# A change to a kernel

A Trainium2 kernel in raw Bass. Each change is traced through the code before it is run; then its result is given, and at the end why.

## The inputs

From the reference program:

~~~python
D_MODEL = 1024
BATCH = 1
SEQ = 256
DEPTH = 4
N_MIXERS = 3
HEAD_DIM = 64
PLE_DIM = 256
D_FF = 4 * D_MODEL
NORM_EPS = 1e-6
NEG_INF = -1e30
Q_BLOCK = 128
REL_BUCKETS = 32
REL_MAX_DIST = 128
REL_HEADS = D_MODEL // HEAD_DIM
DA_HEADS = D_MODEL // (2 * HEAD_DIM)
DA_IN = 3 * D_MODEL
NSA_HEADS = D_MODEL // HEAD_DIM
NSA_KV_GROUPS = 4
NSA_GROUP_SIZE = NSA_HEADS // NSA_KV_GROUPS
NSA_CMP_LEN = 32
NSA_CMP_STRIDE = 16
NSA_CMP_HIDDEN = 256
NSA_SEL_LEN = 64
NSA_TOP_N = 16
NSA_WINDOW = 512
NSA_Q_CHUNK = 64
NSA_FORCE_SCORE = 1e4
NSA_KV_DIM = NSA_KV_GROUPS * HEAD_DIM
NSA_IN = NSA_HEADS * HEAD_DIM + 6 * NSA_KV_DIM + 3 * NSA_HEADS
FOX_HEADS = D_MODEL // HEAD_DIM
FOX_IN = 3 * D_MODEL + FOX_HEADS
N_DA = (DEPTH + 2) // 3
N_NSA = (DEPTH + 1) // 3
N_FOX = DEPTH // 3
DEPTH_2 = 2
D_FF_2 = 2816
SSD_EXPAND = 2
SSD_D_INNER = SSD_EXPAND * D_MODEL
SSD_HEAD_DIM = 64
SSD_HEADS = SSD_D_INNER // SSD_HEAD_DIM
SSD_GROUPS = 4
SSD_HPG = SSD_HEADS // SSD_GROUPS
def setup_inputs(seed=0):
    out = dict(first_inputs(seed))
    for name, value in second_inputs(seed + 1).items():
        if name != "x":
            out[name + "_2"] = value
    return out
def setup_inputs(seed=0):
    import zlib
    import numpy as np
    out = dict(_drawn_inputs(seed))
    spreads = {}
    factors = {'da_subln': 2.905,
     'ln_ffn1_2': 8.0,
     'ln_mix_2': 7.162,
     'conv_b_2': 30.361,
     'd_skip_2': 28.112,
     'ssd_norm_2': 39.371,
     'q_lora_norm_2': 8.0,
     'kv_lora_norm_2': 8.0,
     'q_norm_2': 8.0,
     'k_norm_2': 8.0,
     'ln_ffn2_2': 8.0}
    for name, (base, spread) in spreads.items():
        noise = np.random.default_rng([zlib.crc32(name.encode()), seed]).standard_normal(out[name].shape)
        drawn = base * np.exp(spread * noise) if base else spread * noise
        out[name] = __import__('jax').numpy.asarray(drawn.astype(out[name].dtype))
    for name, factor in factors.items():
        out[name] = (out[name] * factor).astype(out[name].dtype)
    return out
~~~

## The kernel

This version passes the check below. Parts that the changes do not touch are left out, as marked.

~~~python
import math
from contextlib import ExitStack, contextmanager
import numpy as np
import concourse.bass as bass
from concourse import mybir
from concourse.alu_op_type import AluOpType as ALU
F32 = mybir.dt.float32
F32R = mybir.dt.float32r
I32 = mybir.dt.int32
ACT = mybir.ActivationFunctionType
AX = mybir.AxisListType
P = 128
D = 1024
S = 256
# ... lines 15 to 30 left out
class Track:
    def __init__(self, eng):
        self.eng, self.n, self.per, self.i, self.last = eng, {}, {}, None, None
        self.m = 0
    def adds(self, s, k=1):
        self.n[s] = self.n.get(s, 0) + k
        self.last = s
        return k
    def skip(self, s, k=1):
        self.n[s] = self.n.get(s, 0) + k
    def sofar(self, s, back=0):
        v = self.n.get(s, 0) - back
        if self.i is not None and self.per.get(s, 0):
            return self.i * self.per[s] + v
        return v
    def next(self, s, k=1):
        self.skip(s, k)
        return self.sofar(s)
    def seen(self, s, back=0):
        if self.n.get(s, 0) - back <= 0 and self.i is not None:
            raise ValueError(f"{s.name}: the first turn would wait for nothing")
        return self.n.get(s, 0) - back > 0
    @contextmanager
    def loop(self, turns, per):
        start = dict(self.n)
        with self.eng.Fori(0, turns) as i:
# ... lines 57 to 59 left out
        if got != {s: v for s, v in per.items() if v}:
            raise ValueError(f"a turn adds { {s.name: v for s, v in got.items()} }, stated { {s.name: v for s, v in per.items()} }")
        for s, v in per.items():
            self.n[s] = start.get(s, 0) + turns * v
# ... lines 64 to 111 left out
def build(nc, d, out, stop=None):
    ctx = ExitStack()
    with ctx:
# ... lines 115 to 122 left out
        ah, al = ahl[:, :, 0, :], ahl[:, :, 1, :]
# ... lines 124 to 133 left out
        ps = ctx.enter_context(nc.psum_tensor("ps", [P, 8, 512], F32))
# ... lines 135 to 139 left out
        s_mm = sem("s_mm")
        s_md = sem("s_md")
# ... lines 142 to 152 left out
        s_uh = sem("s_uh")
# ... lines 154 to 163 left out
        s_ol = sem("s_ol")
# ... lines 165 to 184 left out
        s_od = sem("s_od")
# ... lines 186 to 268 left out
        orow = yT[:, :, :].rearrange("p c t -> p (c t)").rearrange("p (q n) -> p q n", q=NT)
# ... lines 270 to 279 left out
        bank = lambda b: ps[:, b, :].rearrange("p (g t) -> p g t", g=2)
# ... lines 281 to 299 left out
        def sp_wide(E, w, cols, kc=DC):
# ... lines 301 to 317 left out
        def sp_glu(E, w13, w2, between=None):
# ... lines 319 to 323 left out
            for u in range(n):
# ... lines 325 to 327 left out
                if u == 4 and between is not None:
                    between(E)
        def act_hi(E):
            n = E.m
            if n >= len(sizes):
                return
            E.m += 1
            if n >= NS:
                E.eng.wait_ge(*read[n - NS])
            slot = n % NS
            E.eng.wait_ge(s_raw[slot], landed[n])
            nc.scalar.activation(wh[:, slot, 0:sizes[n]], raw[:, slot, 0:sizes[n]], ACT.Copy).then_inc(s_hi, E.adds(s_hi))
        def dve_lo(E):
            n = E.m
            if n >= len(sizes):
                return
            E.m += 1
            slot = n % NS
            E.eng.wait_ge(s_hi, n + 1)
            nc.vector.tensor_tensor(wl[:, slot, 0:sizes[n]], raw[:, slot, 0:sizes[n]], wh[:, slot, 0:sizes[n]].bitcast(F32), ALU.subtract).then_inc(s_lo, E.adds(s_lo))
# ... lines 348 to 359 left out
        def pe_T(E, xa, xb, b0, s, cols=S, kc=DC, k0=0, first=True, final=True, width=S, between=None):
            n, a, b = pe_block(E, cols, kc)
            nm = cols // P
            for m in range(nm):
                o = ps[:, b0 + m // 2, (m % 2) * S:(m % 2) * S + width]
                c = slice(m * P, (m + 1) * P)
                for k in range(kc):
                    last = mm3(o, a[:, k, c], b[:, k, c], xa[:, k0 + k], xb[:, k0 + k], first and k == 0 and m % 2 == 0, final and k == kc - 1 and m % 2 == 1)
                if m == nm - 1:
                    ends(E, n, last, s)
                elif m % 2 and final:
                    last.then_inc(s, E.adds(s))
                if between is not None:
                    between(m)
        def pe_freeing(E, b0, s):
            n, a, b = pe_block(E, S, DC)
            for k in range(DC):
                for m in range(2):
                    c = slice(m * P, (m + 1) * P)
                    last = mm3(bank(b0)[:, m, :], a[:, k, c], b[:, k, c], ah[:, k], al[:, k], k == 0 and m == 0, k == DC - 1 and m == 1)
# ... lines 380 to 382 left out
        def mm2(o, wa, wb, k, start, stop):
            both = ahl[:, k].rearrange("p a t -> p (a t)")
            if stop:
                nc.tensor.matmul(o[:, 0:S], wb, ah[:, k], start=False, stop=False)
                return nc.tensor.matmul(o, wa, both, start=False, stop=True)
            nc.tensor.matmul(o, wa, both, start=start, stop=False)
            return nc.tensor.matmul(o[:, 0:S], wb, ah[:, k], start=False, stop=False)
        def pe_wide(E, b0, s, between=None):
            n, a, b = pe_block(E, S, DC)
            for m in range(2):
                c = slice(m * P, (m + 1) * P)
                for k in range(DC):
                    last = mm2(ps[:, b0 + m, :], a[:, k, c], b[:, k, c], k, k == 0, k == DC - 1)
                    if between is not None and m == 0 and k == 3:
                        between()
                if m:
                    ends(E, n, last, s)
        def dve_halves(E, b0, dst):
            E.eng.wait_ge(s_md, E.next(s_md))
# ... lines 402 to 405 left out
        def pe_pair(E, b0, s, after=None, xa=ah, xb=al, first=True, final=True, s2=None):
            n0, a0, l0 = pe_block(E, S, DC)
            n1, a1, l1 = pe_block(E, S, DC)
            for k in range(DC):
                E.eng.wait_ge(s_ol, E.next(s_ol))
                for j, n, a, b in ((0, n0, a0, l0), (1, n1, a1, l1)):
                    for m in range(2):
                        c = slice(m * P, (m + 1) * P)
                        last = mm3(bank(b0 + j)[:, m, :], a[:, k, c], b[:, k, c], xa[:, k], xb[:, k],
                                   first and k == 0 and m == 0, final and k == DC - 1 and m == 1)
                    if k == DC - 1:
                        ends(E, n, last, s2 if j and s2 is not None else s)
                if after is not None:
                    after(k)
        def pe_rows(E, xa, xb, out, s, cols=512, kcs=(4, 4)):
# ... lines 421 to 437 left out
        def pe_sums(E, pair, pairs, b, at=0):
# ... lines 439 to 472 left out
        def act_square(E, pair, src, s=s_sq):
# ... lines 474 to 489 left out
        def act_normed(E, nch, b, oh, mid=0, hi=0):
            act_std(E, nch, b)
            for _ in range(mid):
# ... lines 493 to 496 left out
            for _ in range(hi):
                act_hi(E)
        def dve_normed(E, src, gcol, nch, b, oh, ol, mid=0, lo=0):
            dve_rstd(E)
            for _ in range(mid):
                dve_lo(E)
            E.eng.wait_ge(s_rb, E.next(s_rb))
            def low(c):
                E.eng.wait_ge(s_oh, E.next(s_oh))
                nc.vector.tensor_tensor(ol[:, c, :], tn[:, c, :], oh[:, c, :].bitcast(F32), ALU.subtract).then_inc(s_ol, E.adds(s_ol))
# ... lines 507 to 512 left out
            for _ in range(lo):
                dve_lo(E)
        def act_scaled(E, gcol, squares=True, his=(), chunks=range(DC), freed=False):
            for c in chunks:
                if freed:
                    E.eng.wait_ge(s_fr, E.next(s_fr))
                if c in his:
                    for _ in range(his[c]):
                        act_hi(E)
                E.eng.wait_ge(s_x, E.next(s_x))
                if gcol is None:
                    nc.scalar.activation(ah[:, c, :], xT[:, c, :], ACT.Copy).then_inc(s_oh, E.adds(s_oh))
                else:
                    nc.scalar.activation(ah[:, c, :], xT[:, c, :], ACT.Copy, scale=gcol(c)).then_inc(s_oh, E.adds(s_oh))
                if squares and c % 2:
                    act_square(E, c // 2, xT[:, c - 1:c + 1, :], s_qd if c < 6 else s_sq)
        def dve_scaled(E, gcol, c):
            E.eng.wait_ge(s_oh, E.next(s_oh))
            if gcol is None:
                nc.vector.tensor_tensor(al[:, c, :], xT[:, c, :], ah[:, c, :].bitcast(F32), ALU.subtract).then_inc(s_ol, E.adds(s_ol))
            else:
                nc.vector.scalar_tensor_tensor(out=al[:, c, :], in0=xT[:, c, :], scalar=gcol(c), in1=ah[:, c, :].bitcast(F32),
                                               op0=ALU.mult, op1=ALU.subtract).then_inc(s_ol, E.adds(s_ol))
        ssq = view(sm, 616, [P, NT, 2])
        def act_rows_post(E, gcol, squares, ahead):
            for _ in range(ahead):
# ... lines 539 to 545 left out
            def scaled(q):
                E.eng.wait_ge(s_yk, E.next(s_yk))
                nc.scalar.activation(orow[:, q, 0:512], ps[:, 4 + 2 * q, :], ACT.Copy, scale=r2[:, q:q + 1]).then_inc(s_ywa, E.adds(s_ywa))
# ... lines 549 to 558 left out
        def dve_rows_post(E, post, gcol, ahead):
            for _ in range(ahead):
                dve_lo(E)
            for q in range(NT):
# ... lines 563 to 567 left out
                nc.vector.tensor_scalar(orow[:, q, 512:D], ps[:, 5 + 2 * q, :], r2[:, q:q + 1], None, ALU.mult).then_inc(s_ywd, E.adds(s_ywd))
# ... lines 569 to 577 left out
        def pe_row_chunks(E, b):
            for c in (2 * b, 2 * b + 1):
                for q in range(NT):
                    o = ps[:, 6 + b % 2, (c % 2) * S + q * P:(c % 2) * S + (q + 1) * P]
                    last = nc.tensor.transpose(o, orow[:, q, c * P:(c + 1) * P], ident[:, :])
            last.then_inc(s_yt, E.adds(s_yt))
        def pe_held(n, b):
            for _ in range(n):
                nc.tensor.matmul(ps[:, b, 0:S], ah[:, 0, 0:P], ah[:, 0], start=True, stop=True)
        def pe_rows_turned(E, held=0):
# ... lines 588 to 595 left out
        def pe_outs(E, late):
            for u in range(4):
                E.eng.wait_ge(s_ol, E.next(s_ol, 2))
                blk, a, b = pe_block(E, D, 2)
                for q in range(NT):
                    if u == 0 and q == 1:
                        E.eng.wait_ge(s_od, E.sofar(s_od))
                    t = slice(q * P, (q + 1) * P)
                    for h in range(2):
                        for k in range(2):
                            w = slice(512 * h, 512 * h + 512)
                            last = mm3(ps[:, 4 + 2 * q + h, :], ah[:, 2 * u + k, t], al[:, 2 * u + k, t], a[:, k, w], b[:, k, w],
# ... lines 608 to 616 left out
        def pe_down(E, u, n, s, after=None):
# ... lines 618 to 643 left out
        def pe_mlp(E):
            back, hs0 = E.n.get(s_hr, 0), E.n.get(s_hs, 0)
            def h(u, between=None):
# ... lines 647 to 650 left out
                pe_wide(E, 2 - 2 * (u % 2), s_md, between)
# ... lines 652 to 654 left out
            pe_pair(E, 0, s_md, lambda k: pe_rows_later(E, k))
# ... lines 656 to 683 left out
        def dve_mlp(E):
# ... lines 685 to 690 left out
            for u in range(2):
                E.eng.wait_ge(s_md, E.next(s_md))
                relu(u)
            for u in range(N_MLP):
# ... lines 695 to 701 left out
                nc.vector.tensor_tensor(hl[:, u % 4], rr[:, u % 2], hh[:, u % 4].bitcast(F32), ALU.subtract).then_inc(s_hl, E.adds(s_hl))
# ... lines 703 to 717 left out
        def dve_p_rows(E):
            E.eng.wait_ge(s_pth, E.next(s_pth))
            nc.vector.tensor_tensor(pTl[:, :, :], bank(0), pT[:, :, :].bitcast(F32), ALU.subtract).then_inc(s_ptl, E.adds(s_ptl))
        def pe_ple(E):
            E.eng.wait_ge(s_ptl, E.next(s_ptl))
            n, a, b = pe_block(E, D, 2)
            for m in range(DC):
# ... lines 725 to 727 left out
                if m == DC - 1:
                    ends(E, n, last, s_md)
                elif m % 2:
                    last.then_inc(s_md, E.adds(s_md))
            pe_rows_turned(E)
            pe_pair(E, 4, s_mm, lambda k: pe_rows_later(E, k))
            E.skip(s_sg, 4)
            pe_T(E, ah, al, 6, s_mm)
            pe_freeing(E, 7, s_mm)
        def act_ple(E, gcol):
            act_hi(E)
            def gate(j):
                E.eng.wait_ge(s_mm, E.next(s_mm))
                nc.scalar.activation(sg[:, 2 * j:2 * j + 2, :], bank(4 + j), ACT.Tanh, scale=0.5).then_inc(s_sg, E.adds(s_sg))
            gate(0)
            gate(1)
            act_hi(E)
            act_hi(E)
            gate(2)
            act_hi(E)
            act_scaled(E, gcol, chunks=range(0, 4), freed=True)
            gate(3)
# ... lines 750 to 752 left out
        def dve_ple(E, gcol):
            dve_lo(E)
            def add(j):
                w = sg[:, 2 * j:2 * j + 2, :]
                E.eng.wait_ge(s_md, E.next(s_md))
# ... lines 758 to 789 left out
        def dve_fin(E):
            E.eng.wait_ge(s_xt, 4)
            for q, h, _ in ROWS:
# ... lines 793 to 795 left out
        def sp_fin(E):
            rows = out[0].rearrange("(q p) n -> q p n", p=P)
            for i, (q, h, _) in enumerate(ROWS):
# ... lines 799 to 801 left out
        def pe_glu(E, s_up, final=False):
            base, tgs, hs0 = E.n.get(s_hr, 0), E.n.get(s_tg, 0), E.n.get(s_hs, 0)
            def h(u, between=None):
                if u >= 2:
                    E.eng.wait_ge(s_hs, hs0 + 2 * u - 3)
                pe_wide(E, 2, s_md, between)
# ... lines 808 to 812 left out
                pe_wide(E, 0, s_md)
# ... lines 814 to 817 left out
            pe_pair(E, 0, s_md)
# ... lines 819 to 836 left out
            for b in range(4):
                if b == 2:
                    E.eng.wait_ge(s_ywd, E.next(s_ywd, 2))
                for c in (2 * b, 2 * b + 1):
                    for q in range(NT):
                        o = ps[:, b, (c % 2) * S + q * P:(c % 2) * S + (q + 1) * P]
                        last = nc.tensor.transpose(o, orow[:, q, c * P:(c + 1) * P], ident[:, :])
                last.then_inc(s_yt, E.adds(s_yt))
        def act_glu(E, final=False):
# ... lines 846 to 865 left out
            for q in range(NT):
                E.eng.wait_ge(s_dn, E.next(s_dn))
                nc.scalar.activation(orow[:, q, 0:512], ps[:, 4 + 2 * q, :], ACT.Copy).then_inc(s_ywa, E.adds(s_ywa))
                E.skip(s_dn)
        def dve_rows(E):
            for q in range(NT):
                E.eng.wait_ge(s_dn, E.next(s_dn, 2))
                nc.vector.tensor_copy(orow[:, q, 512:D], ps[:, 5 + 2 * q, :]).then_inc(s_ywd, E.adds(s_ywd))
        def dve_glu(E):
# ... lines 875 to 878 left out
            for u in range(N_GLU):
# ... lines 880 to 883 left out
                else:
                    E.eng.wait_ge(s_md, E.next(s_md))
                nc.vector.tensor_tensor(g, g if u else bank(0), rstd, ALU.mult).then_inc(s_tg, E.adds(s_tg))
                if u == 0:
                    E.eng.wait_ge(s_md, E.next(s_md))
# ... lines 889 to 902 left out
                nc.vector.tensor_tensor(hl[:, u % 4], g, hh[:, u % 4].bitcast(F32), ALU.subtract).then_inc(s_hl, E.adds(s_hl))
                dve_lo(E)
        def dve_added(E, scale, gcol=None, los=(0, 0, 0, 1), s=s_x, ready=s_md, b0=4):
            for b in range(4):
# ... lines 907 to 915 left out
                for _ in range(los[b]):
                    dve_lo(E)
        v4 = vv.rearrange("p q (j n) -> p q j n", n=P)
        o4 = orow.rearrange("p q (j n) -> p q j n", n=P)
# ... lines 920 to 927 left out
        LATER = tuple(s for turn in AHEAD for s in turn)
        def pe_strip(E, kind, b, m, blk, s=s_mm):
# ... lines 930 to 932 left out
            for k in range(DC):
                if kind == "v":
                    last = mm3(o, ah[:, k, c], al[:, k, c], wa[:, k, :], wb[:, k, :], m == 0 and k == 0, m == 1 and k == DC - 1)
                else:
                    last = mm3(o, wa[:, k, c], wb[:, k, c], ah[:, k], al[:, k], m == 0 and k == 0, m == 1 and k == DC - 1)
            if m:
                ends(E, n, last, s)
        def act_strip(E, kind, i, b, rooted="k"):
# ... lines 941 to 969 left out
        def pe_attention_strips(E, score, value, wide, evicted, scd, rooted="k", tail=None):
            n, e, pc, od = 8, *(E.n.get(s, 0) for s in (s_e, s_pc, s_od))
            order = FIRST + LATER
            def turn(j):
                E.eng.wait_ge(s_e, e + j + 1)
                if j:
                    E.eng.wait_ge(s_pc, pc + j)
                for c in range(2):
                    for t in range(3):
                        mm = nc.tensor.transpose(ps[:, 4 + c, t * P:(t + 1) * P], scb[:, j % 2, c, t * P:(t + 1) * P], ident[:, :])
                mm.then_inc(s_pt, E.adds(s_pt))
            def values(j):
                E.eng.wait_ge(s_pc, pc + j + 1)
                if j == n - 1:
                    E.eng.wait_ge(s_od, od + j - 1)
                elif j and j < n - 2:
                    E.eng.wait_ge(s_od, od + j)
# ... lines 987 to 1001 left out
            for j in range(n):
# ... lines 1003 to 1009 left out
                turn(j)
                if j + 2 >= n and tail is not None:
                    tail(j + 2 - n, od)
# ... lines 1013 to 1018 left out
            for s in (s_e, s_pc, s_od):
# ... lines 1020 to 1023 left out
        def act_attention(E, n, squares=False, strips=None, rooted="k", deep=16, tail=None, finish=None):
# ... lines 1025 to 1031 left out
            def probs(j):
                E.eng.wait_ge(s_pt, E.next(s_pt))
                nc.scalar.activation(ptb[j % 2][:, :, :], ps[:, 4:6, 0:384], ACT.Copy).then_inc(s_pc, E.adds(s_pc))
            def square(j):
                E.eng.wait_ge(s_od, E.next(s_od))
# ... lines 1037 to 1042 left out
            for j in range(n):
                if j < deep:
                    probs(j)
# ... lines 1046 to 1051 left out
                if j >= deep:
                    probs(j)
# ... lines 1054 to 1064 left out
            else:
                E.skip(s_od, n)
        def dve_attention(E, n, kind, table, wide=64, strips=None, deep=16, tail=None):
# ... lines 1068 to 1083 left out
            def out(j):
# ... lines 1085 to 1097 left out
                if wide == P:
                    dst = orow.rearrange("p q (j c n) -> p c q j n", c=2, n=P)[:, :, :, j % 4, :]
                else:
                    dst = orow.rearrange("p q (j c n) -> p c q j n", c=2, n=64)[:, :, :, j % 8, :]
                if kind == "da":
                    nc.vector.tensor_tensor(otmp[:, :, :, :], src, rb, ALU.mult).then_inc(s_d, E.adds(s_d))
                    E.eng.wait_ge(s_d, E.sofar(s_d))
                    nc.vector.tensor_tensor(o4[:, :, j, :], otmp[:, 0], otmp[:, 1], ALU.add).then_inc(s_od, E.adds(s_od))
                elif kind == "nsa" and j >= 8:
# ... lines 1107 to 1109 left out
                    nc.vector.tensor_tensor(dst, dst, t, ALU.add).then_inc(s_od, E.adds(s_od))
                else:
                    nc.vector.tensor_tensor(dst, src, rb, ALU.mult).then_inc(s_od, E.adds(s_od))
            scaled(0)
            for j in range(n):
# ... lines 1115 to 1128 left out
                else:
                    for _ in AHEAD[j - 1] if j else FIRST[3:]:
# ... lines 1131 to 1145 left out
        def pe_turn_bank(E, b, src):
            for c in (2 * b, 2 * b + 1):
                for q in range(NT):
                    o = ps[:, b, (c % 2) * S + q * P:(c % 2) * S + (q + 1) * P]
                    last = nc.tensor.transpose(o, src[:, q, c * P:(c + 1) * P], ident[:, :])
            last.then_inc(s_tp, E.adds(s_tp))
        def pe_turn_tail(E):
            def tail(i, od):
                E.eng.wait_ge(s_od, od + 4 + 2 * i)
                for b in ((0, 1), (2,))[i]:
                    pe_turn_bank(E, b, orow)
            def late():
                pe_turn_bank(E, 3, orow)
            return tail, late
        def act_turn(E, scale=1.0, oh=None, banks=range(4)):
            oh = ah if oh is None else oh
            for b in banks:
# ... lines 1163 to 1166 left out
                last.then_inc(s_uh, E.adds(s_uh))
        def dve_turn(E, scale=1.0, oh=None, ol=None, banks=range(4)):
            oh, ol = (ah, al) if oh is None else (oh, ol)
            for b in banks:
                E.eng.wait_ge(s_uh, E.next(s_uh))
                for c in (2 * b, 2 * b + 1):
                    sc = scale(c) if callable(scale) else scale
                    last = nc.vector.scalar_tensor_tensor(out=ol[:, c, :], in0=bank(b)[:, c % 2, :], scalar=sc, in1=oh[:, c, :].bitcast(F32),
                                                          op0=ALU.mult, op1=ALU.subtract)
                last.then_inc(s_ol, E.adds(s_ol, 2))
        xrow = orow
# ... lines 1178 to 1242 left out
        def pe_start(E):
            E.eng.wait_ge(s_g, E.next(s_g))
            for _ in range(10):
# ... lines 1246 to 1259 left out
        def pe_chunks(E, b0, s):
            n, a, b = pe_block(E, S, DC)
            for m in range(2):
                c = slice(m * P, (m + 1) * P)
                for k in range(DC):
                    if m == 0:
                        E.eng.wait_ge(s_ol, E.next(s_ol))
                    last = mm3(bank(b0)[:, m, :], a[:, k, c], b[:, k, c], ah[:, k], al[:, k], m == 0 and k == 0, m == 1 and k == DC - 1)
            ends(E, n, last, s)
        def act_start(E, gcol):
# ... lines 1270 to 1274 left out
            for c in range(DC):
                E.eng.wait_ge(s_x0, c // 2 + 1)
                nc.scalar.activation(ah[:, c, :], xT[:, c, :], ACT.Copy, scale=gcol(c)).then_inc(s_oh, E.adds(s_oh))
# ... lines 1278 to 1289 left out
        def dve_start(E, gcol):
# ... lines 1291 to 1300 left out
            for _ in range(3):
# ... lines 1302 to 1308 left out
        def dve_lam_end(E):
            E.eng.wait_ge(s_mixa, E.next(s_mixa, 2))
            for n, layer in enumerate(DA_L):
                nc.vector.tensor_scalar(lamn[:, n:n + 1], lsum[:, n, 1:2], lsum[:, n, 0:1], -LAM_INIT[layer], ALU.subtract, ALU.add).then_inc(s_d, E.adds(s_d))
# ... lines 1313 to 1315 left out
        def sp_qkv(E, w, between=None, narrow=None):
            for n, (kind, i) in enumerate(FIRST + LATER):
                at = 1024 * "qkv".index(kind) + S * i
                sp_cols(E, w[:, at:at + S], S, DC)
                if n == 1:
                    if between is not None:
                        between(E)
                    if narrow is not None:
                        sp_cols(E, narrow, 16, 8)
        def pe_first(E, b, s=s_mm):
# ... lines 1326 to 1336 left out
        def pe_da(E, layer):
            evicted, scd = evictions(E, "k"), E.n.get(s_scd, 0)
            score = pe_scores_heads(lambda j: qk[:, j, 1, :])
            if layer == 0:
                pe_chunks(E, 0, s_mm)
                pe_T(E, ah, al, 1, s_km)
            else:
                pe_pair(E, 0, s_mm, s2=s_km)
# ... lines 1345 to 1363 left out
            def turned(banks):
                for b in banks:
                    E.eng.wait_ge(s_mix, E.next(s_mix))
                    pe_turn_bank(E, b, orow)
            turned((0, 1))
            return lambda: turned((2, 3))
        def act_da(E, layer):
# ... lines 1371 to 1384 left out
            act_attention(E, 8, True, tail=root, finish=lambda: act_turn(E, gain, banks=(0, 1)))
# ... lines 1386 to 1391 left out
        def dve_subln(E, half):
# ... lines 1393 to 1396 left out
            E.eng.wait_ge(s_od, E.sofar(s_od))
# ... lines 1398 to 1425 left out
        def pe_fox(E):
            evicted, scd = evictions(E, "qk"), E.n.get(s_scd, 0)
            score = pe_scores_heads(lambda j: qk[:, j, 1, :], True)
            pe_pair(E, 0, s_km)
            pe_added_sums(E, 3, 3)
            pe_narrow(E, 16, 8, ah, al, 2, s_km)
# ... lines 1432 to 1450 left out
        def act_fox(E):
# ... lines 1452 to 1458 left out
            act_attention(E, 8, False, None, "qk", tail=lambda i: act_turn(E, banks=(i,)))
            act_turn(E, banks=(2, 3))
        def dve_fox(E):
# ... lines 1462 to 1483 left out
            nc.vector.tensor_tensor(fm[h, :], fm[h, :], fn[h, :], ALU.subtract).then_inc(s_d, E.adds(s_d))
# ... lines 1485 to 1492 left out
            for at in (32, 96):
                last = nc.vector.tensor_tensor(fcl[at:at + H64, :], fc[h, :], fcl[h, :].bitcast(F32), ALU.subtract)
            last.then_inc(s_go, E.adds(s_go))
            for _ in range(2):
                dve_lo(E)
            dve_attention(E, 8, "fox", False, 64, tail=lambda: dve_turn(E, banks=(0, 1)))
            dve_turn(E, banks=(2, 3))
# ... lines 1500 to 1534 left out
        def pe_nsa(E):
            for name in NSA_EV:
                nsa_ev[name] = E.next(s_ev)
            scd, e, pcs, od = (E.n.get(s, 0) for s in (s_scd, s_e, s_pc, s_od))
# ... lines 1539 to 1575 left out
            def turn(j):
                E.eng.wait_ge(s_e, e + j + 1)
                if j:
                    E.eng.wait_ge(s_pc, pcs + j)
                for c in range(2):
                    for t in range(3):
                        mm = nc.tensor.transpose(ps[:, 4 + c, t * P:(t + 1) * P], scb[:, j % 2, c, t * P:(t + 1) * P], ident[:, :])
                mm.then_inc(s_pt, E.adds(s_pt))
            def values(j):
                E.eng.wait_ge(s_pc, pcs + j + 1)
                if j:
                    E.eng.wait_ge(s_od, od + j)
# ... lines 1588 to 1593 left out
            pe_pair(E, 0, s_km)
# ... lines 1595 to 1599 left out
            pe_T(E, ah, al, 5, s_km)
            pe_rows(E, ah, al, lambda q: ps[:, 2, 64 * q:64 * q + 48], s_mm, cols=48, kcs=(8,))
# ... lines 1602 to 1612 left out
            for j in range(16):
# ... lines 1614 to 1633 left out
                turn(j)
                if j in (0, 2, 4, 5, 6):
                    pe_strip(E, "v" if j == 6 else "q", 7, 1, blk, s_km if j == 5 else s_mm)
                elif j == 15:
                    E.eng.wait_ge(s_ca, 3)
                    for b in range(2):
                        pe_turn_bank(E, b, orow)
# ... lines 1641 to 1668 left out
            for s in (s_e, s_pc, s_od, s_scd):
                E.skip(s, 16)
            E.eng.wait_ge(s_ca, 4)
            def late():
                for b in range(2, 4):
                    pe_turn_bank(E, b, orow)
# ... lines 1675 to 1691 left out
        def act_nsa(E):
            act_std(E, DC, 3)
            for _ in range(2):
# ... lines 1695 to 1706 left out
            for n in range(2):
                E.eng.wait_ge(s_gb, n + 1)
                nc.scalar.activation(gah[n], gat[n], ACT.Copy).then_inc(s_uh, E.adds(s_uh))
# ... lines 1710 to 1729 left out
            def between(j):
# ... lines 1731 to 1751 left out
            act_attention(E, 16, strips=between, deep=8)
# ... lines 1753 to 1756 left out
        def dve_nsa(E):
# ... lines 1758 to 1778 left out
            for v in range(2):
                E.eng.wait_ge(s_uh, E.next(s_uh))
                nc.vector.tensor_tensor(gal[v], gat[v], gah[v].bitcast(F32), ALU.subtract).then_inc(s_op, E.adds(s_op))
            dve_rooted(E, 5)
            for _ in range(2):
# ... lines 1784 to 1788 left out
            for _ in range(4):
# ... lines 1790 to 1794 left out
            def added(i):
                o = orow[:, i // 2, 512 * (i % 2):512 * (i % 2) + 512]
                E.eng.wait_ge(s_od, E.sofar(s_od))
# ... lines 1798 to 1800 left out
            def between(j):
# ... lines 1802 to 1825 left out
                elif j == 8:
# ... lines 1827 to 1838 left out
                    nc.vector.tensor_tensor(p15, p15, cmx.unsqueeze(3).to_broadcast([P, 4, 8, NCMP]), ALU.subtract).then_inc(s_cm, 1)
# ... lines 1840 to 1853 left out
            dve_attention(E, 16, "nsa", True, strips=between, deep=8)
# ... lines 1855 to 1950 left out
        def act_turnq(E, layer, u):
# ... lines 1952 to 1954 left out
            for i, b in enumerate(TB[u % 2]):
# ... lines 1956 to 1958 left out
                last.then_inc(s_uh, E.adds(s_uh))
        def dve_turnq(E, layer, u):
            norm = gg("ssd_norm_2", layer, 16)
            for i, b in enumerate(TB[u % 2]):
                E.eng.wait_ge(s_uh, E.next(s_uh))
                for c in range(2):
                    last = nc.vector.scalar_tensor_tensor(out=blq[u % 2][:, 2 * i + c, :], in0=bank(b)[:, c, :], scalar=norm(4 * u + 2 * i + c),
                                                          in1=bhq[u % 2][:, 2 * i + c, :].bitcast(F32), op0=ALU.mult, op1=ALU.subtract)
                last.then_inc(s_ol, E.adds(s_ol, 2))
        def pe_ssd(E, layer):
# ... lines 1969 to 1987 left out
            def z_half(i):
                n, a, b = pe_block(E, 512, 4)
                for q in range(NT):
                    for k in range(4):
                        t = slice(q * P, (q + 1) * P)
                        last = mm3(ps[:, q, :], ah[:, 4 * i + k, t], al[:, 4 * i + k, t], a[:, k, :], b[:, k, :], i == 0 and k == 0, i == 1 and k == 3)
# ... lines 1994 to 2017 left out
            pe_pair(E, 0, s_mm)
            pe_narrow(E, 32, 8, ah, al, 7, s_mm)
            for i in range(2, 12):
                if i >= 4:
                    E.eng.wait_ge(s_cin, cin0 + i - 3)
                pe_T(E, ah, al, i % 4, s_mm)
# ... lines 2024 to 2030 left out
            for g in range(4):
# ... lines 2032 to 2053 left out
                if g < 3:
                    pe_T(E, ah, al, 4, s_mm)
                else:
                    pe_narrow(E, 64, 8, ah, al, 4, s_mm)
# ... lines 2058 to 2078 left out
            for u in range(4):
                for b in range(2):
# ... lines 2081 to 2083 left out
                    for k in range(4):
                        if b == 0:
                            E.eng.wait_ge(s_ol, E.next(s_ol))
                        for m in range(4):
# ... lines 2088 to 2090 left out
                            if u == 3 and k == 3 and m == 1:
                                last.then_inc(s_md, E.adds(s_md))
                    ends(E, n, last, s_md if u == 3 else s_wd)
# ... lines 2094 to 2115 left out
        def act_ssd(E, layer):
# ... lines 2117 to 2127 left out
            for i in range(13):
# ... lines 2129 to 2142 left out
                if i >= 1:
                    E.eng.wait_ge(s_u, E.next(s_u))
                    nc.scalar.activation(cex[:, (i - 1) % 2], cout[:, (i - 1) % 4], ACT.Tanh).then_inc(s_uh, E.adds(s_uh))
# ... lines 2146 to 2237 left out
        def dve_latent(E, src, gcol, r, nch, at, oh, ol):
            def low(c):
                E.eng.wait_ge(s_oh, E.next(s_oh))
                nc.vector.tensor_tensor(ol[:, c, :], tn[:, at + c, :], oh[:, c, :].bitcast(F32), ALU.subtract).then_inc(s_ol, E.adds(s_ol))
# ... lines 2242 to 2247 left out
        def dve_ssd(E, layer):
# ... lines 2249 to 2256 left out
            for i in range(13):
# ... lines 2258 to 2276 left out
                if i >= 1:
                    j = SEQ[i - 1]
                    E.eng.wait_ge(s_uh, E.next(s_uh))
# ... lines 2280 to 2410 left out
        def pe_mla(E, layer):
            kc, qc, eight = 5 * layer, 6 * layer, 8 * layer
            ev, sg = E.sofar(s_ev), E.sofar(s_sg)
            E.eng.wait_ge(s_ol, E.next(s_ol, 2))
# ... lines 2415 to 2429 left out
            for b in range(4):
                E.eng.wait_ge(s_ev, ev + 4 + b + 1)
                pe_T(E, ah, al, b, s_mm)
# ... lines 2433 to 2435 left out
            E.eng.wait_ge(s_ol, E.next(s_ol, 4))
# ... lines 2437 to 2454 left out
            pe_T(E, cqh, cql, 0, s_mm, cols=512, kc=4)
            E.eng.wait_ge(s_ev, ev + 4)
            pe_T(E, cqh, cql, 4, s_mm, cols=512, kc=4)
# ... lines 2458 to 2471 left out
            scd, e, pc, od, sg = (E.n.get(s, 0) for s in (s_scd, s_e, s_pc, s_od, s_sg))
# ... lines 2473 to 2480 left out
            def turn(j):
                E.eng.wait_ge(s_e, e + j + 1)
                for c in range(2):
                    for t in range(3):
                        mm = nc.tensor.transpose(ps[:, 4 + c, t * P:(t + 1) * P], scb[:, j % 2, c, t * P:(t + 1) * P], ident[:, :])
                mm.then_inc(s_pt, E.adds(s_pt))
            def values(j):
                E.eng.wait_ge(s_pc, pc + j + 1)
                if j:
                    E.eng.wait_ge(s_od, od + j)
                for c in range(2):
                    o = ps[:, 6, c * S:(c + 1) * S]
                    nc.tensor.matmul(o[:, 0:P], ptb[0][:, c, 0:P], vm[:, 0, j, c, :], start=True, stop=True)
# ... lines 2494 to 2503 stand in the diff
            E.eng.wait_ge(s_qc, qc + 5)
            scores(1)
            gate(1)
            turn(0)
            scores(2)
            values(0)
# ... lines 2510 to 2529 stand in the diff
            E.skip(s_gd, 4)
            pe_pair(E, 4, s_md, xa=bh, xb=bl)
            pe_T(E, bh, bl, 6, s_md)
            pe_T(E, bh, bl, 7, s_md)
        def act_mla(E, layer, gcol):
            kc, qc, eight = 5 * layer, 6 * layer, 8 * layer
            for b in range(2):
                for q in range(NT):
                    for n in range(2):
                        E.eng.wait_ge(s_mm, E.next(s_mm))
                        src = ps[:, 2 * q + n, :].rearrange("p (h a n) -> p h a n", h=2, a=2)
                        j = 2 * b + n
# ... lines 2542 to 2561 left out
            E.eng.wait_ge(s_gd, eight + 4)
            for q in range(NT):
                E.eng.wait_ge(s_mm, E.next(s_mm))
                nc.scalar.activation(qrsq[:, q], ps[:, 2 + q, :].rearrange("p (h n) -> p h n", n=64), ACT.Square).then_inc(s_qc, 1)
            act_hi(E)
            for b, at in enumerate((0, 1, 4, 5)):
                E.eng.wait_ge(s_mm, E.next(s_mm))
                nc.scalar.activation(sqn[:, 2 * b:2 * b + 2, :], bank(at), ACT.Square).then_inc(s_sq, E.adds(s_sq))
                nc.scalar.activation(qkn[:, 2 * b:2 * b + 2, 0, :], bank(at), ACT.Copy).then_inc(s_ev, E.adds(s_ev))
                if b % 2:
                    act_hi(E)
            for b, at in ((0, 3), (1, 6)):
                E.eng.wait_ge(s_tp, E.next(s_tp))
# ... lines 2575 to 2584 stand in the diff
                    for q, (a, b) in enumerate(COLS):
                        x = scb[:, j % 2, c, a:b]
                        act = nc.scalar.activation(x, x, ACT.Exp, bias=nm[:, j % 2, c, q:q + 1], accum_out=sums[:, j % 3, c, q:q + 1])
                act.then_inc(s_e, E.adds(s_e))
            def probs():
                E.eng.wait_ge(s_pt, E.next(s_pt))
                nc.scalar.activation(ptb[0][:, :, :], ps[:, 4:6, 0:384], ACT.Copy).then_inc(s_pc, E.adds(s_pc))
            def turned(b):
                E.eng.wait_ge(s_tp, E.next(s_tp))
                for c in (2 * b, 2 * b + 1):
                    last = nc.scalar.activation(ah[:, c, :], bank(b)[:, c % 2, :], ACT.Copy)
                last.then_inc(s_uh, E.adds(s_uh))
            gate(0)
            exps(0)
            exps(1)
            gate(1)
            probs()
# ... lines 2602 to 2614 stand in the diff
                    act_hi(E)
                E.eng.wait_ge(s_mg, E.next(s_mg))
                nc.scalar.activation(bh[:, c, :], mg[:, c, :], ACT.Copy).then_inc(s_oh, E.adds(s_oh))
            act_scaled(E, gcol, True, {0: 2, 4: 1})
            act_hi(E)
        TWO_PI = 2 * math.pi
        def dve_angles(E):
            nc.vector.tensor_copy(posf, posi[:, :]).then_inc(s_d, E.adds(s_d))
            E.eng.wait_ge(E.last, E.sofar(E.last))
            for q in range(NT):
                last = nc.vector.tensor_scalar(ang[:, q, :], cinv[:, :], posf[:, q:q + 1], None, ALU.mult)
            last.then_inc(s_d, E.adds(s_d))
            E.eng.wait_ge(E.last, E.sofar(E.last))
# ... lines 2628 to 2630 left out
            nc.vector.tensor_scalar(kr2, kr2, magic, None, ALU.subtract).then_inc(s_d, E.adds(s_d))
# ... lines 2632 to 2644 left out
        def dve_key_rope(E):
# ... lines 2646 to 2655 left out
            nc.vector.tensor_tensor(kro[:, :, 0:32], kt[:, 0], kt[:, 1], ALU.subtract)
            nc.vector.tensor_tensor(kro[:, :, 32:64], kt[:, 2], kt[:, 3], ALU.add).then_inc(s_d, E.adds(s_d))
            E.eng.wait_ge(E.last, E.sofar(E.last))
        def dve_query_rope(E, qc):
# ... lines 2660 to 2665 left out
            for x, y, op, at in ((t1, t2, ALU.subtract, 0), (t2, t1, ALU.add, 32)):
# ... lines 2667 to 2676 left out
        def dve_gate1(E, b):
# ... lines 2678 to 2681 left out
            E.eng.wait_ge(s_md, E.next(s_md))
            nc.vector.tensor_tensor(mg[:, 2 * b:2 * b + 2, :], g, bank(4 + b), ALU.mult).then_inc(s_gd, E.adds(s_gd))
        def dve_mla(E, layer, gcol):
# ... lines 2685 to 2706 left out
            for _ in range(3):
# ... lines 2708 to 2721 left out
                op.then_inc(s_scd, E.adds(s_scd))
                E.eng.wait_ge(s_scd, E.sofar(s_scd))
                for q, (a, b) in enumerate(COLS):
                    op = nc.vector.tensor_reduce(nm[:, j % 2, :, q], scb[:, j % 2, :, a:b], AX.X, ALU.max, negate=True)
                op.then_inc(s_mx, E.adds(s_mx))
            def out(j):
                r = rs[:, j % 2]
                E.eng.wait_ge(s_e, E.next(s_e))
                nc.vector.reciprocal(r, sums[:, j % 3]).then_inc(s_d, E.adds(s_d))
                E.eng.wait_ge(s_d, E.sofar(s_d))
                E.eng.wait_ge(s_o, E.next(s_o))
                src = ps[:, 6, :].rearrange("p (c q n) -> p c q n", c=2, q=NT)
                dst = orow.rearrange("p q (j c n) -> p c q j n", c=2, n=P)[:, :, :, j, :]
                nc.vector.tensor_tensor(dst, src, r.unsqueeze(3).to_broadcast([P, 2, NT, P]), ALU.mult).then_inc(s_od, E.adds(s_od))
# ... lines 2736 to 2743 stand in the diff
            dve_lo(E)
            scaled(2)
            out(0)
            scaled(3)
            out(1)
# ... lines 2749 to 2759 stand in the diff
                nc.vector.tensor_tensor(bl[:, c, :], mg[:, c, :], bh[:, c, :].bitcast(F32), ALU.subtract).then_inc(s_ol, E.adds(s_ol))
            for b in range(4):
                g, m = ge2[b][:, :, :], mg[:, 2 * b:2 * b + 2, :]
                E.eng.wait_ge(s_md, E.next(s_md))
                E.eng.wait_ge(s_sg, E.next(s_sg))
                nc.vector.scalar_tensor_tensor(out=g, in0=g, scalar=1.0, in1=bank(4 + b), op0=ALU.add, op1=ALU.mult).then_inc(s_gd, E.adds(s_gd))
                E.eng.wait_ge(s_gd, E.sofar(s_gd))
                nc.vector.tensor_tensor(m, m, g, ALU.add).then_inc(s_mg, E.adds(s_mg, 2))
                if b:
                    low(2 * b - 2)
                    low(2 * b - 1)
                if b in (1, 2):
# ... lines 2772 to 2779 left out
        def act_mix(E):
# ... lines 2781 to 2783 left out
            act_normed(E, DC, 0, ah, hi=1)
# ... lines 2785 to 2799 left out
        def dve_second(E, layer):
# ... lines 2801 to 2803 left out
            dve_normed(E, xT, gg("ln_mix_2", layer, 8), DC, 3, ah, al, lo=1)
# ... lines 2805 to 2814 left out
        def _(eng):
# ... lines 2816 to 2830 left out
        def _(eng):
# ... lines 2832 to 2836 left out
            for _ in range(2 * DEPTH2):
                pool_added(E, 3)
        @block.tensor
        def _(eng):
# ... lines 2841 to 2857 left out
        def _(eng):
# ... lines 2859 to 2862 left out
            for layer in range(DEPTH):
                if layer % 3 == 0:
                    act_da(E, layer)
                    act_subln(E, 1)
                    act_turn(E, lambda c: subl[:, layer // 3:layer // 3 + 1], banks=(2, 3))
# ... lines 2868 to 2880 left out
        def _(eng):
# ... lines 2882 to 2884 left out
            for layer in range(DEPTH):
                if layer % 3 == 0:
# ... lines 2887 to 2892 left out
                    for _ in range(2):
# ... lines 2894 to 2900 left out
                    dve_turn(E, gain, banks=(0, 1))
                    dve_subln(E, 1)
                    dve_turn(E, gain, banks=(2, 3))
# ... lines 2904 to 2934 left out
~~~

## The check

Each version is built for the chip and then run in the instruction-level simulator with its race detector on. The run must end, and the outputs must be finite and agree with the reference within bounds. A version can fail by a data race, a semaphore race, a deadlock, NaN or inf, wrong values, a read of memory that it has not written, or a refusal by the build. The simulator fills memory that was never written with NaN and refuses most reads of bytes that still belong to an earlier tile.

## Change 1, to the kernel above

~~~diff
--- before.py
+++ after.py
@@ -2494,10 +2494,10 @@
                     nc.tensor.matmul(o[:, P:S], ptb[0][:, c, P:2 * P], vm[:, 0, j, c, :], start=True, stop=False)
                     mm = nc.tensor.matmul(o[:, P:S], ptb[0][:, c, 2 * P:], vm[:, 1, j, c, :], start=False, stop=True)
                 mm.then_inc(s_o, E.adds(s_o))
-            def gate(j):
+            def gate(j, between=None):
                 if j:
                     E.eng.wait_ge(s_sg, sg + j)
-                pe_T(E, ah, al, 7, s_mm)
+                pe_T(E, ah, al, 7, s_mm, between=between)
             gate(0)
             E.eng.wait_ge(s_ev, E.sofar(s_ev))
             scores(0)
@@ -2510,20 +2510,24 @@
             turn(1)
             scores(3)
             values(1)
+            turn(2)
             gate(2)
-            turn(2)
             values(2)
             turn(3)
-            gate(3)
+            def banks(m):
+                if m == 0:
+                    E.eng.wait_ge(s_od, od + 3)
+                    for b in range(3):
+                        pe_turn_bank(E, b, orow)
+            def last_bank(k):
+                if k == 2:
+                    E.eng.wait_ge(s_od, od + 4)
+                    pe_turn_bank(E, 3, orow)
+            gate(3, banks)
             values(3)
-            E.eng.wait_ge(s_od, od + 3)
-            for b in range(3):
-                pe_turn_bank(E, b, orow)
             for s in (s_scd, s_e, s_pc, s_od, s_sg):
                 E.skip(s, 4)
-            E.eng.wait_ge(s_od, E.sofar(s_od))
-            pe_turn_bank(E, 3, orow)
-            pe_pair(E, 4, s_md)
+            pe_pair(E, 4, s_md, last_bank)
             pe_T(E, ah, al, 6, s_md)
             E.eng.wait_ge(s_sg, E.sofar(s_sg))
             pe_T(E, ah, al, 7, s_md)
@@ -2575,10 +2579,13 @@
                 nc.scalar.activation(qkr[:, 2 * b:2 * b + 2, 0, :], bank(at), ACT.Copy).then_inc(s_ev, E.adds(s_ev))
             E.eng.wait_ge(s_qc, qc + 5)
             nc.scalar.activation(rq[:, :], rq[:, :], ACT.Sqrt, bias=e192).then_inc(s_qc, 1)
-            def gate(b):
+            def gate(b, turns=()):
                 E.eng.wait_ge(s_mm, E.next(s_mm))
+                for t in turns:
+                    turned(t)
                 nc.scalar.activation(ge2[b][:, :, :], bank(7), ACT.Tanh, scale=0.5).then_inc(s_sg, E.adds(s_sg))
-                act_hi(E)
+                if not turns:
+                    act_hi(E)
             def exps(j):
                 E.eng.wait_ge(s_mx, E.next(s_mx))
                 for c in range(2):
@@ -2602,13 +2609,12 @@
             exps(2)
             probs()
             exps(3)
+            probs()
             gate(2)
             probs()
-            probs()
-            gate(3)
-            for b in range(4):
-                turned(b)
-            for _ in range(2):
+            gate(3, range(3))
+            turned(3)
+            for _ in range(3):
                 act_hi(E)
             for c in range(DC):
                 if c in (2, 4):
@@ -2736,8 +2742,7 @@
             def turned(b):
                 E.eng.wait_ge(s_uh, E.next(s_uh))
                 for c in (2 * b, 2 * b + 1):
-                    last = nc.vector.tensor_tensor(al[:, c, :], bank(b)[:, c % 2, :], ah[:, c, :].bitcast(F32), ALU.subtract)
-                last.then_inc(s_ol, E.adds(s_ol, 2))
+                    nc.vector.tensor_tensor(al[:, c, :], bank(b)[:, c % 2, :], ah[:, c, :].bitcast(F32), ALU.subtract).then_inc(s_ol, E.adds(s_ol))
             E.skip(s_pt, 4)
             scaled(0)
             scaled(1)
@@ -2749,11 +2754,12 @@
             dve_lo(E)
             out(2)
             dve_lo(E)
-            dve_lo(E)
+            for b in range(2):
+                turned(b)
             out(3)
-            for b in range(4):
-                turned(b)
-            for _ in range(2):
+            turned(2)
+            turned(3)
+            for _ in range(3):
                 dve_lo(E)
             def low(c):
                 E.eng.wait_ge(s_oh, E.next(s_oh))
~~~

### Trace

1. Hunks in order.
- PE `gate` gains `between`, passed to `pe_T` (bank 7, `s_mm`).
- PE order: `turn(2)` moves ahead of `gate(2)`. The transposes of banks 0 to 2 (`orow`, `s_tp`, wait `od + 3`) move between the two halves of `gate(3)`. The transpose of bank 3 (wait `od + 4`) moves into `pe_pair` after k = 2.
- ACT `gate(b, turns)`: turned copies (bank b to `ah`, `s_tp`, `s_uh`) run before the Tanh, and that gate has no `act_hi`.
- ACT order: third `probs()` before `gate(2)`, then `gate(3, range(3))`, `turned(3)`, three `act_hi`.
- DVE `turned`: one `s_ol` increment per chunk instead of 2 per bank.
- DVE order: `turned(0)`, `turned(1)` before `out(3)`, one `dve_lo` moved behind.

2. Counts. ACT `probs()` runs after `gate(1)`, after `exps(2)`, after `exps(3)` and after `gate(2)`: four, against four `turn`s. `act_hi`: old 4 in gates + 2 = 6, new 3 + 3 = 6. `dve_lo`: old 1+1+2+2 = 6, new 1+1+1+3 = 6. `s_ol`: eight increments of 1 against four of 2, both 8; `pe_pair` takes `E.next(s_ol)` eight times. `s_tp`: 3 + 1 = 4, four ACT waits. The totals agree.

3. Does `turn(2)` before `gate(2)` break banks 4,5 or `ptb[0]`? PE order is values(1), turn(2), gate(2), values(2), turn(3), gate(3), values(3). values(1) waits `pc + 2`, so ACT has read banks 4,5 before turn(2) writes them. The third `probs()` overwrites `ptb[0]` after the third `s_pt`, which comes from a PE instruction behind values(1); the Trainium skill's TensorE page says matmuls complete in program order, so values(1) has finished reading. turn(3) stands behind values(2), which waits `pc + 3`, so the fourth is alike. turn(2) waits `e + 3`, given by `exps(2)`, which is before ACT's third probs. No cycle here.

4. ACT and PE around gates 2 and 3. ACT: exps(3), probs(2) needs turn(2); gate(2) needs PE gate(2), which waits `sg + 2` from ACT gate(1), already run. probs(3) needs turn(3), which needs values(2), which needs `pc + 3`, given before ACT gate(2). PE gate(3) waits `sg + 3` from ACT gate(2), ahead of ACT's gate(3). All are satisfied.

5. Transposes inside `gate(3)`. In `pe_T`, m = 0 writes bank 7 columns 0:256, then `between(0)` waits `od + 3`. Out(2) needs `s_o` from values(2) and `s_e` from exps(2), both earlier, and the preceding `dve_lo` #2 needs `s_hi` from the hi in ACT gate(1). No dependence on gate(3). The transposes write banks 0 to 2, so bank 7's written-bits stay, and m = 1 carries on with start false as in the ordinary call. `between(1)` does nothing, and `s_mm` rises once, on m = 1.

6. Do banks 0 to 2 still hold scores that DVE must read? `out(2)` stands behind `scaled(3)` on DVE, and `scaled` waits on its own `s_scd`, so `od + 3` implies those reads are complete. Chunks 2b, 2b+1 of `orow` are written by `out(b)` (`dst` places j at columns 256j), so b = 0,1,2 is covered by `od + 3`. Out(3) writes columns 768:1024, disjoint.

7. `ah` and `al` overwritten while gate(3) reads them? ACT's `gate(3, range(3))` first waits `s_mm`, raised by the last matmul of m = 1, then runs `turned`. DVE writes `al` after `s_uh`, so after that same wait. values(3) reads `ptb[0]` and `vm`, and gates 0 to 3 kept `ah`, `al` live through this phase, so earlier writing hits no attention buffer among those printed. This was the sharpest overlap, and the `s_mm` wait orders it.

8. DVE deadlock: `turned(0)`, `turned(1)` precede `out(3)`. They need ACT turned(0), turned(1), which need `s_tp` and `s_mm` from PE gate(3), neither depending on out(3). values(3) waits `od + 3` and `pc + 4`, both available.

9. `pe_pair` with `last_bank`. k = 0,1,2 need three of the four increments from turned(0), turned(1), issued before out(3). Then PE waits `od + 4`; DVE reaches out(3), whose `s_o` came from values(3), earlier on PE. Bank 3 transposes. k = 3 has its increment; k = 4,5 need DVE turned(2), whose ACT side ran in gate(3). k = 6,7 need turned(3), fed by the fourth `s_tp`. `od` was captured as a number, so the `E.skip` before the pair does not alter it.

10. Does the pair need a weight block that is only split after turned(3)? The pair calls `pe_block` twice before k = 0. Name blocks G0..G3 (gates), W0..W3, V0..V3: twelve. ACT's hi calls: 3 in gates, 3 after, 2 at c = 2,4, then 2+1 in `act_scaled`, 1 last: twelve. Their placing fits hi #k waiting for the read of block k: #9, #10 wait V0, V1, #11 V2, #12 V3. So hi #k prepares block k + NS. hi #3 and lo #3 come before the turned copies, giving G2 + NS; W1 = G2 + 3 is covered if NS is at least 3. NS is in a left-out line; `dve_start` contains `for _ in range(3):` and is only consistent with a depth of three or more, not proof. With NS = 3 it is just enough.

11. The delayed hi #4 to #6 wait reads G3, W0, W1. The last two need the pair to finish, which needs DVE turned(3), ahead of DVE's three los. With NS = 3, W2 needs lo #4, asked only after the pair. No cycle.

12. Bank reuse. Pair writes 4,5 after values(3) waited `pc + 4`. `pe_T(..., 6)` overwrites values(3)'s bank 6; `out(3)` read it, and `last_bank` waits `od + 4` first. Bank 7 is rewritten after `E.sofar(s_sg)` = sg + 4, the late Tanh. ACT reads bank b after its `s_tp`, DVE after `s_uh`, while PE is in bank 7, 6, 4, 5 or 3: no shared bank.

13. Names and legality. `turned` in ACT is defined before `gate(3, ...)` is called. DVE's `turned` has one PSUM operand and one SBUF operand, unchanged.

14. Weighing: each moved wait has its producer earlier on every queue. The riskiest new access is `ah`/`al` overwritten ahead of values(3), closed by ACT's `E.eng.wait_ge(s_mm, E.next(s_mm))`. The residual doubt is the weight depth in step 10, a deadlock if NS were 2. The forecast is a pass.

Verdict before the run: it passes the check (chance of passing: 87 in 100).

### Result

The version passed the check. It also gave the right result on a Trainium2 chip.

## Why change 1 passed

A near version failed with a data race:

~~~text
PsumBankConflict: PSUM bank conflict (core 0): DVE READ(ps) and the earlier Activation READ(ps) both use PSUM bank 0, partitions 0-31, and nothing orders them: the earlier instruction is Activation instruction #1209 and engine DVE is only synchronized with Activation instructions through #1208.
Prior Instruction I-23545 : ACT Activation out=[dt.float32r@ahl_set+512:[[4096, 128], [1, 256]]] in=[dt.float32@ps_set+256:[[4096, 128], [1, 256]], 0, 1, 0] func=ActivationFunctionType.Copy  update:S[s_uh]++1
[cut]
~~~

From that version to this one:

~~~diff
--- before.py
+++ after.py
@@ -2600,5 +2600,6 @@
                 E.eng.wait_ge(s_tp, E.next(s_tp))
                 for c in (2 * b, 2 * b + 1):
-                    nc.scalar.activation(ah[:, c, :], bank(b)[:, c % 2, :], ACT.Copy).then_inc(s_uh, E.adds(s_uh))
+                    last = nc.scalar.activation(ah[:, c, :], bank(b)[:, c % 2, :], ACT.Copy)
+                last.then_inc(s_uh, E.adds(s_uh))
             gate(0)
             exps(0)
@@ -2740,6 +2741,6 @@
                 nc.vector.tensor_tensor(dst, src, r.unsqueeze(3).to_broadcast([P, 2, NT, P]), ALU.mult).then_inc(s_od, E.adds(s_od))
             def turned(b):
+                E.eng.wait_ge(s_uh, E.next(s_uh))
                 for c in (2 * b, 2 * b + 1):
-                    E.eng.wait_ge(s_uh, E.next(s_uh))
                     nc.vector.tensor_tensor(al[:, c, :], bank(b)[:, c % 2, :], ah[:, c, :].bitcast(F32), ALU.subtract).then_inc(s_ol, E.adds(s_ol))
             E.skip(s_pt, 4)
~~~

The tightest place is the ACT to DVE handover in the `turned` helpers. Both engines read the same PSUM bank b, and the Trainium skill's PSUM page says two engines on one bank and quadrant at once collide, reads against reads included. Here ACT copies both chunks and only then does `last.then_inc(s_uh, E.adds(s_uh))`. DVE does one `E.eng.wait_ge(s_uh, E.next(s_uh))` before either subtraction. ACT's queue is strict FIFO, and the increment sits on its last read of the bank, so DVE enters bank b after both ACT reads.

The near version raised `s_uh` once per chunk and waited once per chunk. DVE could read chunk 0 of bank 0 while ACT read chunk 1. The message names this: the prior ACT read is at `ps_set+256`, the second half of bank 0, instruction #1209, while DVE is synchronised only through #1208. The instruction on the DVE side is not printed; likely it is the first subtraction of `turned(0)`. The rule is on the skill page and in the message.

Splitting `s_ol` per chunk is safe because PE waits on it only for `al` and `ah`, and `pe_pair` writes banks 4 and 5. ACT's `turned` in `gate(3, range(3))` follows the `s_mm` wait, so `gate(3)` has finished reading `ah` and `al`.

The trace in hindsight. The forecast was right. Step 7 decided the overwrite of `ah` and `al`, and steps 8 and 9 the absence of a cycle. Recounted: six `act_hi` and six `dve_lo` before and after, eight `s_ol`, four `s_tp`. Step 12 orders "DVE after `s_uh`" but checks banks only against PE; it never says that the increment follows both ACT reads, which is the pair the near version broke. Step 10 rested on the unprinted NS and on a guess from `for _ in range(3):`; the pass, in the simulator and on the chip, settles that no deadlock arises there, though not the value of NS.

To carry over. When a handover between two engines reading one PSUM bank is split from per bank to per chunk, check that the first engine's increment still follows its last read of that bank. The signal towards PE may be split more finely where PE then works in other banks.
